# A change to a kernel

A Trainium2 kernel in raw Bass. Each change is traced through the code before it is run; then its result is given, and at the end why.

## The inputs

From the reference program:

~~~python
D_MODEL = 1024
BATCH = 1
SEQ = 128
DEPTH = 2
DEC_BATCH = 1
DEC_SEQ = 512
PAST_LEN = 128
GRID_W = 64
ROPE_BASE = 10000.0
EPS = 1e-6
Q_BLOCK = 128
H_M = 4
DK_M = 64
DV_M = 128
MLSTM_CHUNK = 64
F_BIAS = 3.0
H_A = 8
Q_RANK = 384
KV_RANK = 256
NOPE_A = 64
ROPE_A = 32
V_A = 64
H_D = 4
DK_D = 64
DV_D = 128
D_FF = 4 * D_MODEL
IN_SPLITS = (H_M * DK_M, H_M * DK_M, H_M * DV_M, H_M * DV_M, 4 * H_M,
             Q_RANK, KV_RANK, ROPE_A,
             H_D * 2 * DK_D, H_D * 2 * DK_D, H_D * DV_D,
             3 * D_MODEL)
IN_COLS = (2 * H_M * DK_M + 2 * H_M * DV_M + 4 * H_M + Q_RANK + KV_RANK + ROPE_A
           + 4 * H_D * DK_D + H_D * DV_D + 3 * D_MODEL)
kernel_name = "hybrid_mlstm_mla_diffattn_dit_step"
~~~

The reference program's inputs, by name, type and shape:

~~~text
x_prompt: float32 [1, 128, 1024]
x_sample: float32 [1, 512, 1024]
c: float32 [1, 1024]
cache_mla_ckv: float32 [1, 2, 128, 256]
cache_mla_krope: float32 [1, 2, 128, 32]
cache_diff_k: float32 [1, 2, 128, 4, 128]
cache_diff_v: float32 [1, 2, 128, 4, 128]
state_mlstm_C: float32 [1, 2, 2, 4, 64, 128]
state_mlstm_n: float32 [1, 2, 2, 4, 64]
state_mlstm_m: float32 [1, 2, 2, 4]
c_ctx: float32 [1024]
w_mod: float32 [2, 1024, 6144]
b_mod: float32 [2, 6144]
norm1_g: float32 [2, 1024]
w_in: float32 [2, 1024, 6832]
mlstm_gate_b: float32 [2, 16]
mlstm_norm_g: float32 [2, 512]
mla_q_norm_g: float32 [2, 384]
mla_w_q_up: float32 [2, 384, 768]
mla_kv_norm_g: float32 [2, 256]
mla_w_kv_up: float32 [2, 256, 1024]
diff_lambda: float32 [2, 4, 64]
diff_norm_g: float32 [2, 512]
w_br_mlstm: float32 [2, 512, 1024]
w_br_mla: float32 [2, 512, 1024]
w_br_diff: float32 [2, 512, 1024]
w_out: float32 [2, 1024, 1024]
norm2_g: float32 [2, 1024]
w_ff1: float32 [2, 1024, 4096]
w_ff2: float32 [2, 4096, 1024]
final_norm_g: float32 [1024]
~~~

## The kernel

This version passes the check below. Parts that the changes do not touch are left out, as marked.

~~~python
import math
from contextlib import ExitStack
import numpy as np
import concourse.bass as bass
from concourse import mybir
D = 1024
CTX, LAT, PAST = 128, 512, 128
DEPTH = 2
T = CTX + LAT
TK = T + PAST
HALF = T // 2
P = 128
KD = D // P
H_M, DK_M, DV_M = 4, 64, 128
# ... lines 15 to 22 left out
UNITS = 2 * H_M
ROWS = 32 + H_M
# ... lines 25 to 82 left out
    SQ_USED += _n - 1 if _name != "dn" else 0
NORMS = {"norm1": 0, "kn": 1, "qn": 2, "dn": 3, "norm2": 7}
N_NORMS = 8
SOURCES = {"norm2": 0, "norm1": 8}
N_SOURCES = 16
PAIR_PRODUCTS = 6 * (2 * KD + 2 * 4)
SLOTS = 2 * (5 * H_D + 1)
def products_before(slot):
    return 4 * PAIR_PRODUCTS * slot // SLOTS
def half_tile(n):
    p, r = divmod(n, PAIR_PRODUCTS)
    if r < 12 * KD:
        return p, r // (3 * KD), r % (3 * KD)
    return p, 4 + (r - 12 * KD) // 12, (r - 12 * KD) % 12
def half_tiles_done(slot):
    done = []
    for n in range(products_before(slot), products_before(slot + 1)):
        p, item, at = half_tile(n)
        if at == (3 * KD if item < 4 else 12) - 1:
            done.append((p, item))
    return done
GATE_USE_D = [0, 1, 2, 3, 8, 9, 12, 13]
BRANCH_USE_D = [4, 5, 6, 7, 10, 11, 14, 15]
GATE_BLOCK_D = [0, 1, 2, 3, 6, 7, 9, 10]
BRANCH_BLOCK_D = [4, 5, 8, 11]
def _columns(parts):
    at, out = 0, {}
    for name, n in parts:
        out[name] = (at, at + n)
        at += n
    return out, at
# ... lines 114 to 120 stand in the diff
NEG = -1e30
VALUE_TILES = ((0, 1), (2, 3), (4,), (5,))
def unit(n):
    g, side = divmod(n, 2)
    d, pair = g % 2, g // 2
    h = 2 * pair + side
    return g, d, h, pair, 64 * side
LATE = 4
def key_tiles(d):
    return (0, 1, 2, 3, LATE) if d == 0 else (3, 2, 1, 0, LATE)
def use_tiles(d, i):
    return key_tiles(d)[i:i + 1] if i < 3 else key_tiles(d)[3:5]
def span(d, j):
    if j == LATE:
        return 0, CTX
    return (CTX + P * j, T) if d == 0 else (CTX, CTX + P * (j + 1))
E_AT = [{}, {}]
for _d in range(2):
    _at = 0
    for _j in key_tiles(_d):
        E_AT[_d][_j] = _at
        _at += span(_d, _j)[1] - span(_d, _j)[0]
E_W = _at
def trunk(nc, xT, condT, consts, small_d, past_d, first_d, w_d, yT, o_ckv, o_kr, o_dk, o_dv, o_C, o_m):
    f32, f32r = mybir.dt.float32, mybir.dt.float32r
    ALU, ACT, AX = mybir.AluOpType, mybir.ActivationFunctionType, mybir.AxisListType
    ctx = ExitStack()
    with ctx:
        base = [(nc.sbuf_base + 63) // 64 * 64]
        def at(name, shape, offset, dt=f32):
            return nc.alloc_sbuf_tensor_at(name, shape, dt, offset=offset)
        def sb(name, shape, dt=f32):
            off = base[0]
            base[0] += (int(np.prod(shape[1:])) * 4 + 63) // 64 * 64
            return at(name, shape, off, dt)
        def sem(name):
            return ctx.enter_context(nc.semaphore(name))
        x = sb("x", [P, KD, T])
        act_hi, act_lo = sb("act_hi", [P, KD, T], f32r), sb("act_lo", [P, KD, T], f32r)
        raw = sb("raw", [P, RAW, BLK])
        w_hi, w_lo = sb("w_hi", [P, SPLIT, BLK], f32r), sb("w_lo", [P, SPLIT, BLK], f32r)
# ... lines 162 to 167 stand in the diff
        mods = sb("mods", [P, DEPTH, 48, 2])
        scale1, scale2 = sb("scale1", [P, KD, 2]), sb("scale2", [P, KD, 2])
        cols = sb("cols", [P, 32])
        mod_row = sb("mod_row", [P, 2, 256])
        rs = sb("rs", [P, T])
        sq = sb("sq", [P, 2, T])
        t1, t2 = sb("t1", [P, T]), sq[:, 1, :]
        stage = sb("stage", [P, 2, T])
        crossed = [rs, sq[:, 0, :]]
        A0 = base[0]
        first_mod = at("first_mod", [P, MOD_A, BLK], A0)
        qm, km = at("qm", [P, 2, T], A0), at("km", [P, 2, T], A0 + 5120)
        vm = at("vm", [P, 5, H_M, DV_1], A0 + 10240)
        om_hi, om_lo = at("om_hi", [P, 4, T], A0, f32r), at("om_lo", [P, 4, T], A0 + 10240, f32r)
# ... lines 182 to 188 stand in the diff
        more_bcd = at("more_bcd", [P, 2, T], A0 + 68416)
        bcd = [sq[:, 0, :], sq[:, 1, :], more_bcd[:, 0, :], more_bcd[:, 1, :]]
        rden, ssq = at("rden", [P, 2, 6], A0 + 73536), at("ssq", [P, H_M, 5], A0 + 73600)
        rms = at("rms", [P, H_M, 5], A0 + 73728)
        key_raw = at("key_raw", [P, T], A0 + 61120)
        key_pairs = at("key_pairs", [P, T], A0 + 51200)
        q_a, o_a = at("q_a", [P, H_A, T], A0), at("o_a", [P, 4, T], A0)
        k_a = at("k_a", [P, H_A, TK], A0 + 20480)
        qn_hi, qn_lo = at("qn_hi", [P, KQ, T], A0 + 20480, f32r), at("qn_lo", [P, KQ, T], A0 + 28160, f32r)
        acq = at("acq", [P, KQ, T], A0 + 35840)
        oa_hi, oa_lo = at("oa_hi", [P, 4, T], A0 + 50176, f32r), at("oa_lo", [P, 4, T], A0 + 60416, f32r)
        v_a, ckv = at("v_a", [P, 6, 512], A0 + 45056), at("ckv", [P, KKV, TK], A0 + 45056)
        ckv_hi, ckv_lo = at("ckv_hi", [P, KKV, TK], A0 + 57344, f32r), at("ckv_lo", [P, KKV, TK], A0 + 63488, f32r)
        prob_a = at("prob_a", [P, 2, T], A0 + 57344)
        probT_a = at("probT_a", [P, 4, 5, P], A0 + 62464)
        key_rope = at("key_rope", [P, TK], A0 + 72704)
        q_d, k_d = at("q_d", [P, 4, T], A0), at("k_d", [P, 4, TK], A0 + 10240)
        v_d = at("v_d", [P, 6, 512], A0 + 22528)
        prob_d = at("prob_d", [P, 4, T], A0 + 34816)
        tanh_d = [stage[:, 0, :], stage[:, 1, :], prob_d[:, 0, :], prob_d[:, 1, :]]
        head_sq = [sq[:, 0, :], sq[:, 1, :], rs[:, :], prob_d[:, 0, :]]
        probT_d = at("probT_d", [P, 2, 5, P], A0 + 45056)
        od_hi, od_lo = at("od_hi", [P, 4, T], A0 + 10240, f32r), at("od_lo", [P, 4, T], A0 + 20480, f32r)
        u_hi, u_lo = at("u_hi", [P, KD, T + 2], A0, f32r), at("u_lo", [P, KD, T + 2], A0 + 20544, f32r)
        ff_hi, ff_lo = act_hi, act_lo
        y_hi, y_lo = at("y_hi", [P, 6, T], A0 + 41088, f32r), at("y_lo", [P, 6, T], A0 + 56448, f32r)
        def y_tile(k):
            return (y_hi[:, k, :], y_lo[:, k, :]) if k < 6 else (act_hi[:, k, :], act_lo[:, k, :])
        big = [ctx.enter_context(nc.psum_tensor(f"big{b}", [P, 2, 512], f32)) for b in range(2)]
        four = ctx.enter_context(nc.psum_tensor("four", [P, 4, 512], f32))
        two, last_two = four[:, 0:2, :], four[:, 2:4, :]
        one = [four[:, 2, :], four[:, 3, :]]
        half_banks = [four[:, 3, 0:HALF], four[:, 0, 0:HALF]]
        turned_d = four[:, 1:3, :].rearrange("p a c -> p (a c)")[:, 0:T]
        out_d = [four[:, 2, P:2 * P], four[:, 2, 2 * P:3 * P]]
        def c_(name, rows_=slice(0, P)):
# ... lines 225 to 232 stand in the diff
        key_side = c_("key_side", pair_rows)
        def slot_of(l, block):
            return (l * DENSE + block) % SPLIT
        def slots(n):
            return (two, last_two)[n % 2][:, :, 0:3 * (DV_M + 1)].rearrange("p b (s e) -> p b s e", e=DV_M + 1)
        def num_slot(n, i):
            return slots(n)[:, i // 3, i % 3, :]
        def tokens(i):
            return slice(0, CTX) if i == LATE else slice(CTX + P * i, CTX + P * i + P)
        g_half, g_diff, neg_lam = cols[:, 0:4], cols[:, 4:8], cols[:, 8:9]
        lam_tmp = cols[:, 9:12]
        shift_hi, shift_lo = sem("shift_hi"), sem("shift_lo")
        shift_out = cols[:, 28:32].rearrange("p (s g) -> p s g", g=2)
        neg_max, row_sum = cols[:, 12:16], cols[:, 16:20]
        raw_loaded = [sem(f"raw_loaded{i}") for i in range(RAW)]
        mod_block_used = sem("mod_block_used")
        split_ready, block_used = sem("split_ready"), sem("block_used")
        ready, free = [sem("ready_a"), sem("ready_b")], [sem("free_a"), sem("free_b")]
        cond_loaded = sem("cond_loaded")
        x_loaded, cst_loaded, small_loaded = sem("x_loaded"), sem("cst_loaded"), sem("small_loaded")
        early_loaded = sem("early_loaded")
        first_mod_loaded = [sem(f"first_mod_loaded{i}") for i in range(MOD_A // 4)]
        started = sem("started")
        cond_done = sem("cond_done")
        fifth_ready = sem("fifth_ready")
        half_ready, half_free = [sem("half_ready_a"), sem("half_ready_b")], [sem("half_free_a"), sem("half_free_b")]
        half_gated, half_merged, half_added = sem("half_gated"), sem("half_merged"), sem("half_added")
        out_copied = sem("out_copied")
        gather_done, small_sum = sem("gather_done"), sem("small_sum")
        row_copied, row_turned = sem("row_copied"), sem("row_turned")
        silu_done, mod_kept = sem("silu_done"), sem("mod_kept")
# ... lines 264 to 306 left out
        def prob_tile(i):
            return prob_a[:, i % 3, :] if i % 3 < 2 else t1
# ... lines 309 to 339 left out
        def _(pool):
            def masked(l, n):
                g, d, h, _, _ = unit(n)
                u = H_M * d + h
# ... lines 344 to 349 left out
            def weighted_queries(l, g):
                pool.wait_ge(inter_ready, l * 4 + g + 1)
                nc.gpsimd.tensor_tensor(stage[:, g % 2, 0:LAT], stage[:, g % 2, 0:LAT], qm[:, g // 2, CTX:T],
                                        ALU.mult).then_inc(qw_ready, 1)
            def add_half_branches(l, p):
                for item in range(4):
                    m, h = divmod(item, 2)
                    z = slice(h * HALF, (h + 1) * HALF)
                    pool.wait_ge(half_merged, l * 16 + 4 * p + item + 1)
                    nc.gpsimd.tensor_tensor(y[:, 2 * p + m, z], y[:, 2 * p + m, z], t1[:, z], ALU.add).then_inc(half_added, 1)
                    if h:
                        pool.drain().then_inc(y_done, 1)
            def before_split(l, block):
# ... lines 363 to 365 left out
                if block == FIRST_BLOCK["mo"] + 3:
                    pool.wait_ge(cst_loaded, 16)
                for first, groups in ((FIRST_BLOCK["mo"] + 3, (0,)), (FIRST_BLOCK["acq"], (1,)),
                                      (FIRST_BLOCK["acq"] + 1, (2, 3))):
                    for g in groups if block == first else ():
# ... lines 371 to 374 left out
            for l in range(DEPTH):
                for block in range(DENSE):
# ... lines 377 to 382 left out
                    nc.gpsimd.tensor_tensor(w_hi[:, to, :], raw[:, slot, :],
                                            ones[:, 0:1].to_broadcast([P, BLK]), ALU.mult)
                    pool.drain()
                    nc.gpsimd.tensor_tensor(w_lo[:, to, :], raw[:, slot, :], w_hi[:, to, :].bitcast(f32),
                                            ALU.subtract).then_inc(split_ready, 1)
# ... lines 388 to 392 left out
        def _(pe):
            mm = nc.tensor.matmul
            def block_start(l, b):
                pe.wait_ge(split_ready, l * DENSE + b + 1)
            def project(l, uses, first_block, tiles, nk, hi, lo, n=HALF, arrived=None, more=0, tile=None):
                for p in range(tiles * nk):
# ... lines 399 to 408 left out
                    for h in range(2):
# ... lines 410 to 416 left out
                        first = mm(ps, wh, ah, start=k == 0, stop=False)
                        if q == 0 and h == 0:
                            first.then_inc(block_used, 1)
                        mm(ps, wh, al, start=False, stop=False)
                        last = mm(ps, wl, ah, start=False, stop=k == nk - 1)
                    if k == nk - 1:
                        last.then_inc(ready[uses[m] % 2], 1)
            def project_tokens(l, uses, first_block, arrived=None, behind=None):
# ... lines 425 to 428 left out
                for b in range(4):
# ... lines 430 to 434 left out
                    for t, kk in order:
# ... lines 436 to 440 left out
                        first = mm(outs[t], ah, wh, start=k == 0, stop=False)
                        if t == 0 and kk == 0:
                            first.then_inc(block_used, 1)
                        mm(outs[t], al, wh, start=False, stop=False)
                        last = mm(outs[t], ah, wl, start=False, stop=k == KD - 1)
# ... lines 446 to 451 left out
            def norm_sums(n, first_sq):
                l = n // 2
                pe.wait_ge(gather_done, n + 1)
                for h in range(2):
                    mm(last_two[:, h, 0:HALF], ones, t1[:, h * HALF:(h + 1) * HALF], start=True, stop=False)
                pe.wait_ge(sq_ready, l * SQUARES + first_sq + KD)
                for h in range(2):
                    last = mm(last_two[:, h, 0:HALF], ones, sq[:, (KD - 1) % 2, h * HALF:(h + 1) * HALF],
                              start=False, stop=True)
                last.then_inc(norm_sum, 1)
            def head_sums(l, name, heads):
                for h in heads:
# ... lines 464 to 467 left out
                    for a in range(2):
                        last = mm((two, last_two)[h % 2][:, a, 0:HALF], ones, head_sq[h][:, a * HALF:(a + 1) * HALF],
                                  start=True, stop=True)
                    last.then_inc(head_sum, 1)
            def small_sums(l, t, first_sq, n):
                for k in range(n):
                    pe.wait_ge(sq_ready, l * SQUARES + first_sq + k + 1)
                    for h in range(2):
                        last = mm(t[:, h, 0:HALF], ones, sq[:, k % 2, h * HALF:(h + 1) * HALF],
                                  start=k == 0, stop=k == n - 1)
                    last.then_inc(small_sum if k == n - 1 else sq_used, 1)
            def mod_block(l, n, out):
# ... lines 480 to 487 left out
                for r in range(4):
                    last = mm(out[32 * r:32 * r + 32, :], cond[:, k, :], src[:, 256 * r:256 * r + 256],
                              start=k == 0, stop=k == KD - 1)
                last.then_inc(mod_block_used, 1)
            def mod_turn(l, c, out):
                q = l * MOD_CHUNKS + c
                pe.wait_ge(row_copied, q + 1)
                for j in range(2):
                    last = nc.tensor.transpose(out[:, P * j:P * j + P], mod_row[:, q % 2, P * j:P * j + P], ident)
# ... lines 497 to 557 left out
            def merge_a(l, slot):
                for n in range(products_before(slot), products_before(slot + 1)):
# ... lines 560 to 577 left out
                    one_product = mm(half_banks[h], src, moving, start=at == 0, stop=at == 3 * nk - 1)
# ... lines 579 to 582 left out
            def attend_d(l):
                units = attention_units(H_D, 1)
                n = len(units)
                def scores(i):
# ... lines 587 to 593 left out
                    for c in range((k1 - k0) // w):
                        for m, use in enumerate(uses):
                            ps, b, _ = buf(use)
                            r = slice(64 * m, 64 * m + 64)
                            last = mm(ps[:, c, 0:w], q_d[r, h, q0:q1], k_d[r, h, k0 + c * w:k0 + c * w + w],
# ... lines 599 to 601 left out
                def turn(i):
# ... lines 603 to 605 left out
                    for c in range(1 if t == LATE else 5):
                        if c == 4 and i:
                            pe.wait_ge(out_copied, l * 20 + i)
                        last = nc.tensor.transpose(turned_d[:, P * c:P * c + P], src[:, P * c:P * c + P], ident)
                    last.then_inc(pT_ready, 1)
                def values(i):
# ... lines 612 to 615 left out
                    for c in range(1 if t == LATE else 5):
                        last = mm(out_d[i % 2], v_d[:, c if t == LATE else c + 1, P * h:P * h + P],
# ... lines 618 to 629 left out
            def attend(l, beside):
                units = attention_units(H_A, 2)
                def scores(i):
# ... lines 633 to 641 left out
                    for c in range((k1 - k0) // n):
                        last = mm(ps[:, c, 0:n], q_a[:, h, q0:q1], k_a[:, h, k0 + c * n:k0 + c * n + n],
                                  start=True, stop=True)
                    last.then_inc(ready[b], 1)
                def turn(i):
# ... lines 647 to 651 left out
                    for c in range(1 if t == LATE else 5):
                        out = two[:, 0, P * c:P * c + P] if c < 4 else two[:, 1, 0:P]
                        last = nc.tensor.transpose(out, src[:, P * c:P * c + P], ident)
                    last.then_inc(pT_ready, 1)
                def values(j):
# ... lines 657 to 662 left out
                    for c in range(1 if t == LATE else 5):
                        for g in range(2):
                            turned = probT_a[:, (2 * j + g) % 4, c, :]
                            r, h = slice(64 * g, 64 * g + 64), 2 * p + g
                            if t == LATE:
                                last = mm(one[1][r, 0:CTX], v_a[:, 0, V_A * h:V_A * h + V_A], turned,
                                          start=True, stop=True)
                            else:
                                last = mm(one[0][r, P * t:P * t + P], v_a[:, c + 1, V_A * h:V_A * h + V_A], turned,
# ... lines 672 to 686 left out
            for l in range(DEPTH):
# ... lines 688 to 702 left out
                for name, n in (("mg", 1), ("mq", 2), ("mk", 2)):
                    project(l, USE[name], FIRST_BLOCK[name], n, KD, act_hi, act_lo)
                def output_gate(m):
                    project(l, USE["mo"][m:], FIRST_BLOCK["mo"] + m, 1, KD, act_hi, act_lo)
                def key_columns():
                    pe.wait_ge(cst_loaded, 16)
                    pe.wait_ge(vm_ready, l + 1)
                    pe.wait_ge(qk_ready, l + 1)
                    for j in range(2):
                        mm(two[:, 0, P * j:P * j + P], km[:, j, 0:CTX], ident, start=True, stop=True)
                    pe.wait_ge(rows_ready, l + 1)
                    for t in range(5):
                        last = mm(two[:, 1, ROWS * t:ROWS * t + ROWS], rows[0][:, P * t:P * t + P],
                                  ident[0:ROWS, 0:ROWS], start=True, stop=True)
                    last.then_inc(colsT_ready, 1)
                def floor_columns():
                    pe.wait_ge(expm_ready, l + 1)
                    pe.wait_ge(colsT_copied, l + 1)
                    for i in range(5):
                        a = ROWS * (5 + i)
                        last = mm(two[:, 1, a:a + ROWS], rows[5][:, tokens(i)], ident[0:ROWS, 0:ROWS],
                                  start=True, stop=True)
                    last.then_inc(ecol_ready, 1)
                def broadcast(i):
                    half, part = divmod(i, 3)
                    use = USE["bc"][i]
                    wait_free(pe, l, use)
                    t, b, _ = buf(use)
                    if part < 2:
                        pieces = [(2 * half + part, 0, CTX, T)]
                    else:
# ... lines 734 to 741 stand in the diff
                    d, pair = g % 2, g // 2
                    use = USE["ms"][4 * g + i]
                    wait_free(pe, l, use)
                    t, b, _ = buf(use)
                    for j in use_tiles(d, i):
                        s0, _ = queries(j)
                        q0, q1 = span(d, j)
                        o = P if j == LATE else 0
                        for side in range(2):
                            r = slice(64 * side, 64 * side + 64)
                            last = mm(t[:, side, o:o + q1 - q0], km[r, pair, s0:s0 + P], qm[r, pair, q0:q1],
                                      start=True, stop=True)
                    last.then_inc(ready[b], 1)
                def m_values(n):
                    g, d, h, pair, par = unit(n)
                    r = slice(par, par + 64)
                    if n == 0:
                        pe.wait_ge(colsT_copied, l + 1)
                        pe.wait_ge(ecol_copied, l + 1)
                    if n >= 2:
                        pe.wait_ge(num_added if d == 0 else num_read, l * H_M + unit(n - 2)[2] + 1)
                    pe.wait_ge(qw_ready, l * 4 + g + 1)
                    A = ea[:, n % 4, :]
                    order = key_tiles(d)[0:4]
                    for i in order:
                        mm(num_slot(n, i), stage[r, g % 2, P * i:P * i + P], C0[r, 2 * d + pair, 0:DV_M + 1],
                           start=i == 3 or i == order[d], stop=False)
                    for at, i in enumerate(order):
                        pe.wait_ge(a_ready, l * 32 + 8 * g + 2 * at + n % 2 + 1)
                        for j in order[0:at + 1]:
                            a = E_AT[d][j] + CTX + P * i - span(d, j)[0]
                            mm(num_slot(n, i), A[:, a:a + P], vm[:, j + 1, h, 0:DV_M + 1], start=False,
                               stop=j == i == 2 - 2 * d)
                    a = E_AT[d][LATE]
                    mm(num_slot(n, LATE), A[:, a:a + CTX], vm[:, 0, h, 0:DV_M + 1], start=False, stop=False)
                    pe.wait_ge(kw_ready, l * UNITS + 2 * g + 2)
                    mm(num_slot(n, 5), kw[:, g, :], vm[:, 0, h, 0:DV_M + 1], start=False, stop=True)\
                        .then_inc(num_ready, 1)
                def turn_head(h):
                    pe.wait_ge(h_ready, l * H_M + h + 1)
# ... lines 782 to 784 left out
                    for i in range(5):
                        last = nc.tensor.transpose(flat[:, tokens(i)], bc_all[:, h, tokens(i)], ident)
# ... lines 787 to 832 left out
                for i, tiles in enumerate(VALUE_TILES):
# ... lines 834 to 836 left out
                    for tt, t in enumerate(tiles):
                        for kk in range(KKV):
                            wh, wl = w_hi[:, slot, 512 * kk:512 * kk + 512], w_lo[:, slot, 512 * kk:512 * kk + 512]
                            ah, al = ckv_hi[:, kk, P * t:P * t + P], ckv_lo[:, kk, P * t:P * t + P]
                            first = mm(ps[:, tt, :], ah, wh, start=kk == 0, stop=False)
                            if t + kk == 0:
                                first.then_inc(block_used, 1)
                            mm(ps[:, tt, :], al, wh, start=False, stop=False)
                            last = mm(ps[:, tt, :], ah, wl, start=False, stop=kk == KKV - 1)
# ... lines 846 to 881 left out
        def _(act):
# ... lines 883 to 892 left out
            def load_logarithm():
                f(cols[:, 27:28], eps, ACT.Ln)
            def inverse_root(n, norm):
                act.wait_ge(rs_used, n // 2 * N_NORMS + norm + 1)
                act.wait_ge(norm_sum, n + 1)
                f(two_parts(rs[:, :]), halves(last_two), ACT.Ln, bias=eps, scale=1.0 / D)
                act.drain()
                f(rs[:, :], rs[:, :], ACT.Exp, scale=-0.5).then_inc(rs_ready, 1)
            def small_root(l, t, norm, n):
                act.wait_ge(rs_used, l * N_NORMS + norm + 1)
                act.wait_ge(small_sum, l * 2 + norm - NORMS["kn"] + 1)
                f(two_parts(rs[:, :]), halves(t), ACT.Ln, bias=eps, scale=1.0 / n)
# ... lines 905 to 909 left out
            def head_roots(l, name, heads):
                for h in heads:
                    act.wait_ge(rs_used, l * N_NORMS + NORMS[name] + 1)
                    act.wait_ge(head_sum, l * 4 + h + 1)
                    f(two_parts(head_sq[h]), halves((two, last_two)[h % 2]), ACT.Ln, bias=eps, scale=1.0 / P)\
# ... lines 915 to 1073 left out
            f(t1[:, 0:32 * KD].rearrange("p (k g) -> p k g", g=32), cond[:, :, :], ACT.Tanh, scale=0.5).then_inc(cond_done, 1)
# ... lines 1075 to 1077 left out
            for l in range(DEPTH):
                if l == 0:
# ... lines 1080 to 1083 left out
                    act.dma_start(cst[:, EARLY:], consts[:, EARLY:]).then_inc(cst_loaded, 16)
# ... lines 1085 to 1098 left out
                f(rows[5][:, :], rows[1][:, :], ACT.Abs)
                act.drain()
                f(rows[5][:, :], rows[5][:, :], ACT.Exp, scale=-1.0)
                act.drain()
                f(rows[5][:, :], rows[5][:, :], ACT.Ln, bias=ones[0:ROWS, 0:1]).then_inc(soft_rows, 1)
# ... lines 1104 to 1119 left out
                def weights_of_state(g):
                    if g >= 2:
                        act.wait_ge(num_ready, l * UNITS + 2 * (g - 2) + 2)
                    else:
                        act.wait_ge(bc_copied, l * 6 + 3)
                    for n in (2 * g, 2 * g + 1):
                        _, d, h, _, par = unit(n)
                        r = slice(par, par + 64)
                        last = f(stage[r, g % 2, 0:LAT], bc_all[r, H_M * d + h, CTX:T], ACT.Exp,
                                 bias=s_("m0", r)[:, H_M * d + h:H_M * d + h + 1])
                    last.then_inc(inter_ready, 1)
                def exps(g, i):
                    d = g % 2
                    for n in (2 * g, 2 * g + 1):
                        _, _, h, _, _ = unit(n)
                        u, row, e = H_M * d + h, 32 * d + h, ea[:, n % 4, :]
                        if i == 0:
                            act.wait_ge(bcd_ready, l * UNITS + n + 1)
                            if g >= 2:
                                act.wait_ge(num_ready, l * UNITS + n - 3)
# ... lines 1140 to 1148 left out
                def keep_values(n):
                    g, d, h, pair, par = unit(n)
                    r = slice(par, par + 64)
                    act.wait_ge(rden_ready, l * UNITS + n + 1)
# ... lines 1153 to 1156 left out
                def head_squares(g):
                    for n in (2 * g, 2 * g + 1):
                        h = unit(n)[2]
                        act.wait_ge(num_added, l * H_M + h + 1)
                        f(bc_all[:, H_M + h, :], bc_all[:, h, :], ACT.Square).then_inc(h_squared, 1)
                act.wait_ge(rows_ready, l + 1)
                f(rows[5][:, :], rows[1][:, :], ACT.Exp, scale=-1.0).then_inc(expm_ready, 1)
                act.dma_start(o_m[l, 0:H_M, :], rows[1][0:H_M, CTX - 1:CTX]).then_inc(state_stored, 16)
                act.dma_start(o_m[l, H_M:UNITS, :], rows[1][32:32 + H_M, 0:1]).then_inc(state_stored, 16)
                output_gate(0)
                act.wait_ge(colsT_ready, l + 1)
                f(acol[:, :, :], two[:, 1, 0:5 * ROWS].rearrange("p (t r) -> p t r", r=ROWS), ACT.Copy)
# ... lines 1169 to 1173 left out
                f(ecol[:, 0:5, :], two[:, 1, 5 * ROWS:10 * ROWS].rearrange("p (t r) -> p t r", r=ROWS), ACT.Copy)\
# ... lines 1175 to 1199 left out
                act.wait_ge(num_added, l * H_M + H_M)
# ... lines 1201 to 1203 left out
                f(rms[:, :, :], ssq[:, :, :], ACT.Ln, bias=eps, scale=1.0 / DV_M)
# ... lines 1205 to 1210 left out
                for h in range(H_M):
# ... lines 1212 to 1282 left out
                for m in range(8):
# ... lines 1284 to 1296 left out
                    for g in range(4):
                        r, o = slice(32 * g, 32 * g + 32), slice(32 * (g ^ 1), 32 * (g ^ 1) + 32)
# ... lines 1299 to 1356 left out
            f(two_parts(rs[:, :]), halves(last_two), ACT.Ln, bias=eps, scale=1.0 / D)
# ... lines 1358 to 1361 left out
        def _(dve):
            v = nc.vector
            def remainder(l, name, k, lo, src, hi, more=0):
                dve.wait_ge(hi_done, l * SPLITS + more + (FIRST_SPLIT[name] + k + 1))
                v.tensor_tensor(lo, src, hi.bitcast(f32), ALU.subtract).then_inc(lo_done, 1)
            def gather(l, first_sq, k):
                if 0 < k < KD - 1:
                    dve.wait_ge(sq_ready, l * SQUARES + first_sq + k + 1)
                    v.tensor_tensor(t1[:, :], sq[:, 0, :] if k == 1 else t1[:, :], sq[:, k % 2, :], ALU.add)\
# ... lines 1371 to 1386 left out
            def merge_d(l, behind):
                dve.wait_ge(half_added, l * 16 + 16)
                for m in range(8):
# ... lines 1390 to 1393 left out
                    v.scalar_tensor_tensor(two_parts(t1[:, :]), two_parts(tanh_d[m % 4]), 1.0, halves(t), ALU.add,
                                           ALU.mult).then_inc(free[b], 1)
                    dve.drain()
                    v.tensor_tensor(y[:, m, :], y[:, m, :], t1[:, :], ALU.add).then_inc(y_done, 1)
# ... lines 1398 to 1400 left out
            def half_branches(l, slot):
                for p, item in half_tiles_done(slot):
# ... lines 1403 to 1405 left out
                    z = slice(h * HALF, (h + 1) * HALF)
# ... lines 1407 to 1410 left out
                    v.scalar_tensor_tensor(t1[:, z], stage[:, m, z], 1.0, half_banks[h], ALU.add, ALU.mult)\
# ... lines 1412 to 1492 left out
            silu = t1[:, 0:32 * KD].rearrange("p (k g) -> p k g", g=32)
# ... lines 1494 to 1498 left out
            def start_lambda(l):
                dve.wait_ge(small_loaded, l * 16 + 16)
                lam = s_("lam").rearrange("p (a d) -> p a d", d=DK_D)
                v.tensor_tensor(t1[:, 0:64], lam[:, 0, :], lam[:, 1, :], ALU.mult)
                v.tensor_tensor(t1[:, 64:128], lam[:, 2, :], lam[:, 3, :], ALU.mult)
                dve.drain()
                v.tensor_reduce(lam_tmp[:, 0:2], t1[:, 0:128].rearrange("p (a d) -> p a d", d=64), AX.X, ALU.add)\
                    .then_inc(lam_sums, 1)
            def finish_lambda(l):
                dve.wait_ge(lam_exps, l + 1)
                v.tensor_tensor(lam_tmp[:, 2:3], lam_tmp[:, 1:2], lam_tmp[:, 0:1], ALU.subtract)
                dve.drain()
                v.tensor_tensor(neg_lam, lam_tmp[:, 2:3], s_("lam_init")[:, 0:1], ALU.subtract)
# ... lines 1512 to 1555 left out
            def shift_and_split(l, norm, split_name, first_shift):
                dve.wait_ge(rs_ready, l * N_NORMS + NORMS[norm] + 1)
                for k in range(KD + 1):
                    if k < KD:
                        v.tensor_tensor(y[:, k, :], y[:, k, :], rs[:, :], ALU.mult).then_inc(whole, 1)
                    if k:
                        dve.wait_ge(hi_done, l * SPLITS + FIRST_SPLIT[split_name] + k)
                        for g, a, b in GROUPS:
                            last = v.scalar_tensor_tensor(act_lo[:, k - 1, a:b], y[:, k - 1, a:b],
                                                          mods[:, l, first_shift + k - 1, g:g + 1],
                                                          act_hi[:, k - 1, a:b].bitcast(f32), ALU.add, ALU.subtract)
                        last.then_inc(lo_done, 1)
                    dve.drain()
                v.memset(cols[:, 31:32], 0.0).then_inc(rs_used, 1)
            for l in range(DEPTH):
                if l == 0:
                    dve.wait_ge(x_loaded, 16)
                    for k in range(KD):
                        gather(0, FIRST_SQ["norm1"], k)
                    normalise_x()
                    dve.wait_ge(small_loaded, 16)
                    keep_mod(0, 0, 1, two[:, 0, 256:512])
                    keep_mod(0, 1, 0, two[:, 1, 256:512])
                if l:
                    shift_and_split(l, "norm1", "h1", 0)
                if l == 0:
                    split_first()
                    start_lambda(0)
                    finish_lambda(0)
                v.memset(vm[:, :, :, DV_M:DV_M + 1], 1.0)
                v.memset(ecol[:, 5, :], 1.0)
                use = USE["mg"][0]
                wait_ready(dve, l, use)
                t, b, _ = buf(use)
                v.tensor_scalar(two_parts(rows[0][:, :]), halves(t)[0:ROWS], s_("gb")[0:ROWS, 0:1], None, ALU.add)
                v.tensor_scalar(two_parts(rows[1][:, :]), halves(t)[64:64 + ROWS], s_("gb")[64:64 + ROWS, 1:2], None,
                                ALU.add)
# ... lines 1593 to 1599 stand in the diff
                v.tensor_scalar(rows[1][:, :], rows[1][:, :], 0.0, None, ALU.min)
                dve.drain()
                v.tensor_tensor(rows[1][:, :], rows[1][:, :], rows[5][:, :], ALU.subtract)
                dve.drain()
                def scans(dst, data0, data1, op0, op1, first):
                    for r, a, b_, back in ((0, 0, CTX, 0), (0, CTX, T, 0), (32, 0, CTX, 1), (32, CTX, T, 1)):
                        def w(tile):
                            ap = tile[r:r + H_M, a:b_]
                            return ap[:, ::-1] if back else ap
                        init = 0.0 if first is None or a == 0 else first[r:r + H_M, 0:1]
                        v.tensor_tensor_scan(w(dst), w(data0), w(data1), init, op0, op1)
                    dve.drain()
                scans(rows[2], rows[3], rows[1], ALU.mult, ALU.add, None)
                v.tensor_tensor(rows[0][:, :], rows[0][:, :], rows[2][:, :], ALU.subtract)
# ... lines 1614 to 1620 stand in the diff
                    use = USE["bc"][i]
                    wait_ready(dve, l, use)
                    t, b, _ = buf(use)
                    both = bc_all[:, :, :].rearrange("p (d h) t -> p d h t", h=H_M)
                    if part < 2:
                        last = v.tensor_copy(both[:, :, 2 * half + part, CTX:T], t[:, :, :])
                    else:
                        last = v.tensor_copy(both[:, :, 2 * half:2 * half + 2, 0:CTX],
                                             t[:, :, 0:2 * CTX].rearrange("p d (h t) -> p d h t", t=CTX))
                    last.then_inc(free[b], 1)
                    dve.drain().then_inc(bc_copied, 1)
                def products(g, i):
                    d = g % 2
                    use = USE["ms"][4 * g + i]
                    t, b, _ = buf(use)
                    a = E_AT[d][use_tiles(d, i)[0]]
                    width = sum(span(d, j)[1] - span(d, j)[0] for j in use_tiles(d, i))
                    wait_ready(dve, l, use)
                    for n in (2 * g, 2 * g + 1):
                        _, _, h, _, par = unit(n)
                        e = ea[:, n % 4, :]
                        dve.wait_ge(e_ready, l * 32 + 8 * g + 2 * i + n % 2 + 1)
                        if i == 3:
                            z = E_AT[d][LATE] + (CTX - 1 if d == 0 else 0)
                            v.tensor_scalar(kw[:, g, par:par + 64], ktok[:, DK_M * h:DK_M * h + DK_M], e[:, z:z + 1],
                                            None, ALU.mult).then_inc(kw_ready, 1)
                            dve.drain()
                        v.tensor_tensor(e[:, a:a + width], e[:, a:a + width], t[:, n % 2, 0:width], ALU.mult)\
                            .then_inc(a_ready, 1)
                    dve.drain().then_inc(free[b], 1)
                def divisors(n):
                    _, d, h, pair, par = unit(n)
# ... lines 1653 to 1656 left out
                    dve.wait_ge(num_ready, l * UNITS + n + 1)
                    dve.wait_ge(ecol_copied, l + 1)
                    if d:
                        dve.wait_ge(num_read, l * H_M + h + 1)
# ... lines 1661 to 1666 left out
                    if d:
# ... lines 1668 to 1671 left out
                        rows_ = slice(par, par + 64)
                        v.tensor_copy(c_new[rows_, 2 * d + pair, 0:DV_M + 1], num_slot(n, 5)[rows_, :])
                        dve.drain().then_inc(num_added, 1)
                def head_sums_of(h):
                    dve.wait_ge(h_squared, l * H_M + h + 1)
                    v.tensor_reduce(ssq[:, h, :], bc_all[:, H_M + h, :].rearrange("p (t e) -> p t e", e=DV_M),
# ... lines 1678 to 1697 left out
                for h in range(H_M):
# ... lines 1699 to 1701 left out
                dve.wait_ge(mo_ready, l * H_M + H_M)
                for h in range(H_M + 1):
                    if h < H_M:
                        dve.wait_ge(head_turned, l * H_M + h + 1)
# ... lines 1706 to 1731 left out
                lat = slice(CTX, T)
                dve.wait_ge(key_paired, l * 64 + 64)
                v.tensor_tensor(t1[pair_rows, lat], key_pairs[pair_rows, lat], c_("cos_a", pair_rows), ALU.mult)
                v.tensor_tensor(t2[64:96, lat], key_pairs[96:128, lat], c_("sin_a", slice(96, 128)), ALU.mult)
                v.tensor_tensor(t2[96:128, lat], key_pairs[64:96, lat], c_("sin_a", slice(64, 96)), ALU.mult)
                v.tensor_copy(key_rope[pair_rows, 0:CTX], key_pairs[pair_rows, 0:CTX])
                dve.drain()
                v.tensor_tensor(key_rope[64:96, lat], t1[64:96, lat], t2[64:96, lat], ALU.subtract)
                v.tensor_tensor(key_rope[96:128, lat], t1[96:128, lat], t2[96:128, lat], ALU.add)
# ... lines 1741 to 1743 left out
                v.tensor_tensor(t1[:, lat], x1[:, lat], c_("cos_a"), ALU.mult)
                v.tensor_tensor(t2[:, lat], x2[:, lat], c_("sin_a"), ALU.mult)
                v.tensor_tensor(rs[:, lat], x1[:, lat], c_("sin_a"), ALU.mult)
                v.tensor_tensor(q_temp[:, lat], x2[:, lat], c_("cos_a"), ALU.mult)
                dve.drain()
                v.tensor_tensor(x1[:, lat], t1[:, lat], t2[:, lat], ALU.subtract)
                v.tensor_tensor(x2[:, lat], rs[:, lat], q_temp[:, lat], ALU.add)
                dve.drain()
                def queries_of(h, part):
                    r = slice(32 * (h // 2), 32 * (h // 2) + 32)
                    v.tensor_copy(q_a[64 + 32 * part:96 + 32 * part, h, :], (x1, x2)[part][r, :])
# ... lines 1755 to 1785 left out
                for m in range(8):
# ... lines 1787 to 1789 left out
                    v.tensor_tensor(t1[:, CTX:T], src[:, CTX:T], c_("cos_d"), ALU.mult)
                    v.tensor_tensor(t2[:, CTX:T], crossed[m % 2][:, CTX:T], c_("sin_d"), ALU.mult)
                    dve.drain()
                    v.tensor_tensor(dst[:, CTX:T], t1[:, CTX:T], t2[:, CTX:T], ALU.add)
# ... lines 1794 to 1810 left out
                def split_y(m):
                    for k in {0: (), 7: (6, 7)}.get(m, (m - 1,)):
                        dve.wait_ge(hi_done, l * SPLITS + FIRST_SPLIT["y"] + k + 1)
                        v.scalar_tensor_tensor(y_tile(k)[1], y[:, k, :], 0.5, y_tile(k)[0].bitcast(f32),
                                               ALU.mult, ALU.subtract).then_inc(lo_done, 1)
# ... lines 1816 to 1826 left out
                def split_u(k):
                    dve.wait_ge(hi_done, l * SPLITS + FIRST_SPLIT["u"] + k + 1)
                    for g, a, b in GROUPS:
                        last = v.scalar_tensor_tensor(u_lo[:, k, a:b], x[:, k, a:b], scale2[:, k, g:g + 1],
                                                      u_hi[:, k, a:b].bitcast(f32), ALU.mult, ALU.subtract)
                    last.then_inc(lo_done, 1)
                    dve.drain()
                for m in range(KD):
                    add_to_x(l, USE["wout"][m], m, 2)
                    dve.drain().then_inc(src_ready, 1)
                    if m == 0:
                        dve.wait_ge(shift_hi, l + 1)
                        v.tensor_tensor(u_lo[:, :, T:T + 2], mods[:, l, 24:32, :], u_hi[:, :, T:T + 2].bitcast(f32),
                                        ALU.subtract)
# ... lines 1841 to 1927 left out
def _small(i, l):
    s = np.zeros((P, SMALL_W), np.float32)
    def put(name, a, r=slice(0, P)):
# ... lines 1931 to 1935 left out
    gb = i["mlstm_gate_b"][l].reshape(2, 2, H_M)
    m0 = i["state_mlstm_m"][0, l]
    for d in range(2):
        r = slice(32 * d, 32 * d + H_M)
        s[r, SMALL["gb"][0]] = gb[0, d]
        s[64 + 32 * d:64 + 32 * d + H_M, SMALL["gb"][0] + 1] = gb[1, d]
        s[r, SMALL["m0row"][0]] = m0[d]
    put("m0", m0.reshape(1, UNITS))
# ... lines 1944 to 1947 left out
    for n in range(UNITS):
        _, d, h, pair, par = unit(n)
        c0[par:par + 64, 2 * d + pair, 0:DV_M] = i["state_mlstm_C"][0, l, d, h]
        c0[par:par + 64, 2 * d + pair, DV_M] = i["state_mlstm_n"][0, l, d, h]
    put("C0", c0.reshape(P, -1))
    return s
def _past(i, l):
    s = np.zeros((P, PAST_W), np.float32)
    def features(a):
        return a.T.reshape(-1, P, a.shape[0]).transpose(1, 0, 2).reshape(P, -1)
    s[:, PAST_C["ckv"][0]:PAST_C["ckv"][1]] = features(i["cache_mla_ckv"][0, l])
    kr = i["cache_mla_krope"][0, l].T
    s[64:128, PAST_C["kr"][0]:PAST_C["kr"][1]] = np.concatenate([kr[:16], kr[:16], kr[16:], kr[16:]])
    s[:, PAST_C["dk"][0]:PAST_C["dk"][1]] = features(i["cache_diff_k"][0, l].reshape(PAST, -1))
    s[:, PAST_C["dv"][0]:PAST_C["dv"][1]] = i["cache_diff_v"][0, l].reshape(PAST, -1)
    return s
def _constants():
    s = np.zeros((P, CONST_W), np.float32)
    def put(name, a, r=slice(0, P)):
        s[r, CONST[name][0]:CONST[name][1]] = a
    t = np.arange(LAT)
    row, col = (t // GRID_W).astype(np.float32), (t % GRID_W).astype(np.float32)
    for name, dim in (("d", DK_D), ("a", ROPE)):
        quarter = dim // 4
        inv = np.float32(ROPE_BASE) ** (-np.arange(quarter, dtype=np.float32) / np.float32(quarter))
        ang = np.concatenate([row[:, None] * inv, col[:, None] * inv], axis=-1).astype(np.float32)
        c, z = np.cos(ang).T, np.sin(ang).T
        put("cos_" + name, np.tile(np.concatenate([c, c]), (P // dim, 1)))
        put("sin_" + name, np.tile(np.concatenate([z if name == "a" else -z, z]), (P // dim, 1)))
    p, q = np.arange(P)[:, None], np.arange(P)[None, :]
    put("mask_f", np.where(q >= p, 0.0, NEG))
    put("mask_b", np.where(q <= p, 0.0, NEG))
    put("ident", np.eye(P))
# ... lines 1981 to 1987 stand in the diff
        side[first:first + 16, 0], side[first + 16:first + 32, 1] = 1.0, 1.0
    put("key_side", side)
    put("eps", EPS)
    return s
def kernel(**inputs):
    import concourse.bacc as bacc
    from concourse.bass_utils import run_bass_kernel_spmd as run
    i = {k: np.asarray(v) for k, v in inputs.items()}
    f32 = mybir.dt.float32
    tokens = np.concatenate([i["x_prompt"][0], i["x_sample"][0]])
    blocks = [_blocks(i, l) for l in range(DEPTH)]
    arrays = {
        "in_x": np.ascontiguousarray(tokens.reshape(T, KD, P).transpose(2, 1, 0)),
        "in_cond": np.ascontiguousarray(np.pad(np.stack([i["c_ctx"], i["c"][0]]), ((0, 30), (0, 0)))
                                        .reshape(32, KD, P).transpose(2, 1, 0)),
        "in_const": _constants(),
        "in_small": np.stack([_small(i, l) for l in range(DEPTH)]),
        "in_past": np.stack([_past(i, l) for l in range(DEPTH)]),
        "in_first": blocks[0]["mod"][:MOD_A],
        "in_w": np.stack([blocks[l][kind][index] for kind, l, index in ORDER]),
    }
    outs = {"out_y": (P, KD, T), "out_ckv": (DEPTH, P, KKV, CTX), "out_kr": (DEPTH, ROPE, CTX),
            "out_dk": (DEPTH, P, 4, CTX), "out_dv": (DEPTH, CTX, 512), "out_C": (DEPTH, P, 4, DV_M + 1),
            "out_m": (DEPTH, UNITS, 1)}
    nc = bacc.Bacc("TRN2", target_bir_lowering=False, num_devices=1, dynamic_dma_scratch_size=1024)
    args = [nc.dram_tensor(n, a.shape, f32, kind="ExternalInput").ap() for n, a in arrays.items()]
    args += [nc.dram_tensor(n, s, f32, kind="ExternalOutput").ap() for n, s in outs.items()]
    trunk(nc, *args)
    r = run(nc, [arrays], core_ids=[0]).results[0]
    y = r["out_y"].transpose(2, 1, 0).reshape(T, D)
    ckv = r["out_ckv"].transpose(0, 3, 2, 1).reshape(1, DEPTH, CTX, KV_RANK)
    kr = r["out_kr"].transpose(0, 2, 1)[None]
    dk = r["out_dk"].transpose(0, 3, 2, 1).reshape(1, DEPTH, CTX, H_D, 2 * DK_D)
    dv = r["out_dv"].reshape(1, DEPTH, CTX, H_D, DV_D)
    state = r["out_C"].reshape(DEPTH, 2, DK_M, 2, 2, DV_M + 1).transpose(0, 3, 4, 1, 2, 5).reshape(DEPTH, 2, H_M, DK_M, -1)
    c_new, n_new = state[None, ..., :DV_M], state[None, ..., DV_M]
    m_new = r["out_m"].reshape(1, DEPTH, 2, H_M)
    return y[None, :CTX], y[None, CTX:], ckv, kr, dk, dv, c_new, n_new, m_new
~~~

## The check

Each version is built for the chip and then run in the instruction-level simulator with its race detector on. The run must end, and the outputs must be finite and agree with the reference within bounds. A version can fail by a data race, a semaphore race, a deadlock, NaN or inf, wrong values, a read of memory that it has not written, or a refusal by the build. The simulator fills memory that was never written with NaN and refuses most reads of bytes that still belong to an earlier tile. The race detector takes semaphore waits and drains, with what follows from them, as order. Queue order serves between TensorE's matmuls and transposes, except in the row-tile case below; on another engine it does not order a compute instruction's write after an earlier compute instruction's read, whatever the distance. It also counts as data races, when nothing orders them, two engines on one PSUM bank and 32-partition quadrant, reads included; two matmuls from different row tiles of one tiling mode into one bank and quadrant; and two Pool instructions in which different Q7 cores both read or both write the same 16 partitions, the cores being counted from each operand's start partition. A wait on an engine's compute instruction covers its earlier compute instructions. Most reads of SBUF or PSUM bytes last written under another tensor's name are refused, padding included.

## Change 1, to the kernel above

~~~diff
--- before.py
+++ after.py
@@ -114,7 +114,7 @@
 SMALL, SMALL_W = _columns([("bmod", 48), ("n1", 8), ("n2", 8), ("ng_m", 4), ("ng_q", KQ), ("ng_kv", KKV),
                            ("ng_d", 4), ("gb", 2), ("m0row", 1), ("m0", UNITS), ("lam", 256), ("lam_init", 2),
                            ("fin", 8), ("C0", 4 * DV_1)])
-CONST, CONST_W = _columns([("ones", P), ("ident", P), ("eps", 1), ("cos_d", LAT), ("sin_d", LAT), ("cos_a", LAT), ("sin_a", LAT), ("mask_f", P),
+CONST, CONST_W = _columns([("ones", P), ("ident", P), ("eps", 8), ("cos_d", LAT), ("sin_d", LAT), ("cos_a", LAT), ("sin_a", LAT), ("mask_f", P),
                            ("mask_b", P), ("row_sel", UNITS * P), ("key_side", 2)])
 EARLY = CONST["eps"][1]
 PAST_C, PAST_W = _columns([("ckv", KKV * PAST), ("kr", PAST), ("dk", 4 * PAST), ("dv", H_D * DV_D)])
@@ -162,6 +162,7 @@
         y_at = base[0]
         y = sb("y", [P, KD, T])
         bc_all = at("bc_all", [P, UNITS, T], y_at)
+        cst_at = base[0]
         cst = sb("cst", [P, CONST_W])
         small = sb("small", [P, SMALL_W])
         cond = sb("cond", [P, KD, 32])
@@ -182,7 +183,9 @@
         mo_th = at("mo_th", [P, 4, T], A0 + 20672)
         ea = at("ea", [P, 4, E_W], A0 + 30912)
         rows = [at("row0", [ROWS, T], A0 + 53440), at("row1", [ROWS, T], A0 + 56000), t1[0:ROWS, :], rs[0:ROWS, :],
-                at("row4", [ROWS, T], A0 + 58560), at("row5", [ROWS, T], A0 + 61120)]
+                None, at("row5", [ROWS, T], A0 + 61120)]
+        row_parts = at("row_parts", [P, T], A0 + 58560, f32r)
+        row_zeros = at("row_zeros", [P, T], A0 + 58560)
         c_new = at("c_new", [P, 4, DV_1], A0 + 53440)
         acol, ecol = at("acol", [P, 5, ROWS], A0 + 63680), at("ecol", [P, 6, ROWS], A0 + 64448)
         ktok, kw = at("ktok", [P, 256], A0 + 65344), at("kw", [P, 4, P], A0 + 66368)
@@ -225,8 +228,9 @@
             return cst[rows_, CONST[name][0]:CONST[name][1]]
         def s_(name, rows_=slice(0, P)):
             return small[rows_, SMALL[name][0]:SMALL[name][1]]
-        ones, ident, eps = c_("ones"), c_("ident"), c_("eps")
-        row_sel = c_("row_sel").rearrange("p (u c) -> p u c", c=P)
+        ones, ident, eps = c_("ones"), c_("ident"), c_("eps")[:, 0:1]
+        row_sel = at("row_pick", [P, UNITS * P], cst_at + 4 * CONST["row_sel"][0], f32r)[:, :]\
+            .rearrange("p (u c) -> p u c", c=P)
         C0 = s_("C0").rearrange("p (a e) -> p a e", e=DV_1)
         masks = [c_("mask_f"), c_("mask_b")]
         pair_rows = slice(64, 128)
@@ -734,8 +738,7 @@
                         pieces = [(2 * half + g, CTX * g, 0, CTX) for g in range(2)]
                     for h, o, a, z in pieces:
                         for d in range(2):
-                            r = slice(32 * d, 32 * d + H_M)
-                            last = mm(t[:, d, o:o + z - a], row_sel[r, H_M * d + h, :], rows[4][r, a:z],
+                            last = mm(t[:, d, o:o + z - a], row_sel[:, H_M * d + h, :], row_parts[:, a:z],
                                       start=True, stop=True)
                     last.then_inc(ready[b], 1)
                 def m_scores(g, i):
@@ -1593,7 +1596,13 @@
                 dve.drain().then_inc(gate_rows, 1)
                 v.tensor_copy(two_parts(key_raw[pair_rows, :]), halves(t)[0:64]).then_inc(free[b], 1)
                 v.memset(rows[2][:, :], 0.0)
-                v.memset(rows[4][:, :], 0.0)
+                v.memset(t1[:, :], 0.0)
+                dve.drain()
+                for first in (32, 96):
+                    v.tensor_copy(row_parts[first:first + 32, :], t1[first:first + 32, :])
+                if l == 0:
+                    dve.wait_ge(cst_loaded, 16)
+                    v.tensor_copy(row_sel, c_("row_sel").rearrange("p (u c) -> p u c", c=P))
                 v.memset(rows[3][:, :], 1.0)
                 dve.drain().then_inc(key_kept, 1)
                 dve.wait_ge(soft_rows, l + 1)
@@ -1614,7 +1623,10 @@
                 dve.drain()
                 scans(rows[3], rows[0], rows[0], ALU.max, ALU.max, s_("m0row"))
                 v.tensor_tensor(rows[1][:, :], rows[2][:, :], rows[3][:, :], ALU.add)
-                v.tensor_scalar(rows[4][:, :], rows[3][:, :], -1.0, None, ALU.mult)
+                v.tensor_scalar(row_parts[0:ROWS, :], rows[3][:, :], -1.0, None, ALU.mult)
+                dve.drain()
+                v.scalar_tensor_tensor(row_parts[64:64 + ROWS, :], rows[3][:, :], -1.0,
+                                       row_parts[0:ROWS, :].bitcast(f32), ALU.mult, ALU.subtract)
                 dve.drain().then_inc(rows_ready, 1)
                 def keep_broadcast(i):
                     half, part = divmod(i, 3)
@@ -1981,7 +1993,8 @@
     put("ones", 1.0)
     rsel = np.zeros((P, UNITS, P))
     for u in range(UNITS):
-        rsel[32 * (u // H_M) + u % H_M, u, :] = 1.0
+        for part in (0, 64):
+            rsel[part + 32 * (u // H_M) + u % H_M, u, :] = 1.0
     put("row_sel", rsel.reshape(P, -1))
     side = np.zeros((P, 2))
     for first in range(64, P, 32):
~~~

### Trace

**1. The hunks.**
- `CONST`: `eps` widens from 1 to 8 columns; `EARLY` and all later columns move by 7.
- `cst_at` records the address of `cst`.
- `rows[4]` becomes `None`; `row_parts` (f32r, [128, 640]) and `row_zeros` (f32) sit at `A0 + 58560`.
- `eps` is sliced to one column; `row_sel` becomes a new f32r tensor `row_pick` over the `row_sel` bytes of `cst`.
- `broadcast`: the matmul reads all 128 partitions of `row_sel` and `row_parts`.
- DVE: `t1` is zeroed and copied to two quadrants of `row_parts`; at `l == 0`, `cst` is copied to `row_pick` in place.
- DVE: high and low parts of `-rows[3]` go into `row_parts`.
- Host: `rsel` gains a second one at partition +64.

**2. Column arithmetic.** `EARLY` = 128 + 128 + 8 = 264. `row_sel` starts at 264 + 4·512 + 2·128 = 2568, byte 10272, a multiple of 32. It spans 8·128 = 1024 columns, to 3592, where `key_side` begins, so `row_pick` lies inside `cst`. `put("eps", EPS)` fills all eight columns, and `[:, 0:1]` keeps the bias at [P, 1]. `cst` grows by 28 bytes, at most one 64-byte step in `sb`.

**3. Footprint of `row_parts`.** 640·4 = 2560 bytes, 58560 to 61120, ending where `row5` and `key_raw` begin. The byte range equals that of `row4`; the partitions grow from 36 to 128. Other names on these bytes include `oa_hi`, `oa_lo`, `ckv_hi`, `prob_a` and `y_lo`, which reach them in later phases of a layer. `row_zeros` appears in no printed instruction. A leftover `rows[4]` would now index `None`; the three printed uses are all replaced.

**4. Is every partition written under the name `row_parts` before the matmul?** `ROWS` = 36.
- copies: 32:64 and 96:128
- `tensor_scalar`: 0:36
- `scalar_tensor_tensor`: 64:100

The union is 0:128, over all 640 columns, and all four writes repeat at `l = 1`. The overlaps 32:36 and 96:100 are rewritten after several `dve.drain()` calls. `row_parts[0:ROWS].bitcast(f32)` is the same tensor, read after a drain.

**5. Are the sources finite?** A zero weight times NaN would spoil the sum. `v.memset(rows[3][:, :], 1.0)` fills 0:36, the scans overwrite 0:4 and 32:36, and 4:32 keep 1.0. The high part there is −1, the low part 0, and `rsel` is zero on those rows. For u = 0 the ones stand at partitions 0 and 64; for u = 7 at 32 + 3 = 35 and 99. Partition 99 of `row_parts` holds the low part of `rows[3]` row 35. Each output is high + low = −`rows[3]`, the value `rows[4]` held.

**6. Neighbours on DVE.** `v.memset(rows[2][:, :], 0.0)` writes `t1[0:36]`, and the next instruction `v.memset(t1[:, :], 0.0)` writes the same bytes with no drain between. This is write after write, same engine, same value. The check names write after read as the pair that queue order leaves open; the Trainium skill ("PSUM — Partial Sum Buffer") states that the VectorE queue is strict FIFO. Whether the detector counts this pair is not settled by those statements, so it stays a possible B.

The copy reads `t1[32:64]` after the new drain. The next write there is the scan into `rows[2][32:36]`, behind `dve.drain().then_inc(key_kept, 1)`. The read of `rows[3]` by the low-part instruction is followed by `dve.drain().then_inc(rows_ready, 1)`.

**7. Does the wider memset hit an earlier reader of `t1[36:128]`?** At `l = 0`, `start_lambda` reduces `t1[:, 0:128]`, and `gather` feeds `norm_sums` on PE. The DVE readers precede `dve.drain().then_inc(gate_rows, 1)`. PE's read precedes the `mg` projection, and DVE runs `wait_ready(dve, l, use)` on `USE["mg"][0]`, a wait that covers PE's earlier instructions. At `l = 1`, Pool's reads of `t1` in layer 0 are covered by `dve.wait_ge(half_added, l * 16 + 16)` = 16 in `merge_d`. ACT's write for `cond_done` comes before the `hi_done` increments that DVE waits on before `mg` can start. All printed readers are ordered.

**8. Does the write to `row_parts` at `l = 1` overrun layer 0's readers?** PE's reads of `y_lo` (56448 to 71808), `ckv_hi` and `prob_a` in layer 0 precede layer 1's `mg` on the PE queue, so the wait of step 7 covers them. DVE's own accesses lie behind drains. Later overwriting of these bytes by `oa_hi` and `ckv_hi` follows the broadcast matmuls, which DVE awaits in `keep_broadcast`.

**9. The in-place copy.** `cst_loaded` reaches 16 from the one printed `act.dma_start(cst[:, EARLY:], ...)`, issued at `l == 0` ahead of `soft_rows` on ACT. DVE waits for it after incrementing `gate_rows` and before `key_kept`. The printed order puts the DMA (line 1084) before the gate work (line 1099), and `free[b]` is already incremented; the ACT lines between are left out. No cycle shows. A wait for the full 16 of a single DMA is met in one way only.

Source and destination are identical addresses, element for element, not a shifted overlap, which is the case the Trainium skill ("VectorE: DVE Perf Modes") measures as wrong. The read is under `cst`, written by the DMA under `cst`. The write puts `row_pick` on columns 2568 to 3592. Printed later reads of `cst` take narrower columns (`ones`, `ident`, `eps`, `cos_*`, `sin_*`, masks, `key_side`), none inside that range. At `l = 1` the copy is skipped and `row_pick` remains the last writer.

**10. PE order.** `key_columns` holds `pe.wait_ge(rows_ready, l + 1)`, incremented on a drain after all new DVE writes. The call order of `key_columns` and `broadcast` is left out. The old matmul read `rows[4]`, whose only printed release is this same increment, and no wait was removed.

**11. Operand legality.** Both matmul operands are f32r with K = 128, M = 128, N = 512 (`CTX:T`) or 128; each output stays within bank d. Both are produced by DVE writes into f32r tensors, as `act_lo` is. The old form used row tiles 0 and 32; now all use the full array. For `part == 2`, two groups with `start=True, stop=True` share a bank on disjoint columns; neither accumulates. `scalar_tensor_tensor` has both SBUF inputs at partition 0, so the start-partition refusal that the Trainium skill ("VectorE: DVE Perf Modes") describes does not apply. Its output starts at 64 with 36 partitions; the printed `tensor_scalar` reads `halves(t)[64:64 + ROWS]` in that shape, and `key_raw[pair_rows]` is written at 64 from partition 0. The 32-partition copies start on quadrant boundaries.

**12. Weighing.** No fault certain on every schedule was found. Possible ones, in order of meeting: a build refusal over f32r writes or the alias, then the double memset of `t1[0:36]` as B, then a name refusal at `row_pick`. The riskiest new access is the 128-partition read of `row_parts`, closed by the two zero copies with the high and low writes and `dve.drain().then_inc(rows_ready, 1)`. The version is expected to pass.

Verdict before the run: it passes the check (chance of passing: 66 in 100).

### Result

The version failed with a data race.

~~~text
RaceCondition: Single-core race (core 0)
WRITE(t1_67) without proper synchronization with prior op WRITE(t1_67) which is DVE instruction #63, but this WRITE is only synchronized with DVE instructions through #61.
Prior Instruction I-22750 : DVE Memset out=[dt.float32@t1_67_set:[[640, 36], [1, 640]]] mode=Const constant=0 
Current Instruction I-22751 : DVE Memset out=[dt.float32@t1_67_set:[[640, 128], [1, 640]]] mode=Const constant=0 
~~~

## Trying a fix

Step 6 found this pair: `v.memset(rows[2][:, :], 0.0)` is the prior write, #63, with 36 partitions of `t1`; `v.memset(t1[:, :], 0.0)` is the current one, with 128. The DVE is synchronised only through #61. The second covers the first, so the narrow memset can go.

~~~diff
--- before.py
+++ after.py
@@ -1596,5 +1596,4 @@
                 dve.drain().then_inc(gate_rows, 1)
                 v.tensor_copy(two_parts(key_raw[pair_rows, :]), halves(t)[0:64]).then_inc(free[b], 1)
-                v.memset(rows[2][:, :], 0.0)
                 v.memset(t1[:, :], 0.0)
                 dve.drain()
~~~

One memset now writes every byte of `t1`, including the 36 rows of `rows[2]`, so the reported pair no longer exists and the zeros are the same. The copies still follow a drain, and no semaphore count or address moves. The run stopped early in layer 0, so a later fault may have been hidden: the in-place copy to `row_pick`, the f32r matmuls or their accuracy. The traced orders of the wider accesses favour a pass. Chance of passing: 77 in 100.

The patched version passed the check.

The run confirms that with `v.memset(rows[2][:, :], 0.0)` gone the pair no longer races and that no second fault was hidden behind it; the patched version was not run on a chip. The patch cures the fault: the remaining memset zeroes all of `t1`, `rows[2]` included. It adds no drain or wait and gives up nothing that the change set out to do. A `dve.drain()` between the two memsets would also order them, but would keep a redundant write.

## Why change 1 failed

The check takes waits and drains as order and grants queue order only between TensorE instructions, so two overlapping DVE writes with neither between them race. Before the change, memsets of other tensors followed that of `rows[2]`, then `dve.drain().then_inc(key_kept, 1)` before the scans.

Both memsets write 0, so by the code only the checker objects; the Trainium skill ("PSUM — Partial Sum Buffer") calls the VectorE queue strict FIFO.

The trace in hindsight. Step 6 located the pair and left it as "a possible B". Step 12 then listed it, in order of meeting, after a build refusal that no step had grounded, and forecast a pass. The trace leaned on the FIFO statement and on the check naming write after read. The check's text grants queue order only between TensorE instructions and lists waits and drains as order; neither stands between the two memsets, on any schedule. The printed code also drains between overlapping DVE writes, as `dve.drain().then_inc(key_kept, 1)` stands between the memset of `rows[2]` and the scans that write it. An adjacent overlap with no drain belonged above every speculative fault.

Step 12's "No fault certain on every schedule was found" was therefore false. The other suspicions, f32r writes, the `row_pick` alias and its name, stand unchanged in the patched version, so the check accepts them. The column and partition counts of steps 2, 4 and 5 recount correctly.

To carry over. Where a change adds a DVE write, resolve aliases such as `rows[2]` = `t1[0:ROWS, :]` and compare its bytes with the earlier DVE reads and writes that no drain covers and no wait follows from. A wait on another engine's semaphore serves only where that increment is itself ordered after the earlier DVE access. An overlap of two writes with no such order counts as a race in this check even when both write the same constant.
